# A change to a kernel

A Trainium2 kernel in Tile for eight cores. Each change is traced through the code before it is run; then its result is given, and at the end why.

## The inputs

From the reference program:

~~~python
D_MODEL = 1024
BATCH = 1
SEQ = 1024
DEPTH = 1
N_HEADS = 8
HEAD_DIM = 64
N_KV_HEADS = 2
GROUP = N_HEADS // N_KV_HEADS
ATTN_WIDTH = N_HEADS * HEAD_DIM
KV_WIDTH = 2 * N_KV_HEADS * HEAD_DIM
N_NSA_BRANCHES = 3
CMP_BLOCK = 32
CMP_STRIDE = 16
CMP_HIDDEN = 64
SEL_BLOCK = 64
SEL_TOP_N = 16
WINDOW = 512
Q_BLOCK = 128
POOL_GROUPS = 4
POOL_GROUP_DIM = 128
POOL_WIDTH = POOL_GROUPS * POOL_GROUP_DIM
POOL_WINDOWS = (2, 4, 8, 16)
N_MIXERS = 2
D_FF = 4 * D_MODEL
IN_WIDTH = ATTN_WIDTH + N_NSA_BRANCHES * KV_WIDTH + N_NSA_BRANCHES * N_HEADS + POOL_WIDTH + N_MIXERS * D_MODEL
EPS = 1e-6
NEG = -1e30
FORCE = 1e6
kernel_name = "nsa_pool_gated_hybrid"
_drawn_inputs = setup_float32
def setup_float32(seed: int = 0) -> dict:
    key = jax.random.key(0)
    ks = jax.random.split(key, 16)
    def nrm(k, shape, fan_in):
        return jax.random.normal(k, shape, jnp.float32) * (fan_in ** -0.5)
    def gain(k, shape):
        return 1.0 + 0.02 * jax.random.normal(k, shape, jnp.float32)
    return {
        "x": jax.random.normal(ks[0], (BATCH, SEQ, D_MODEL), jnp.float32),
        "norm1_g": gain(ks[1], (DEPTH, D_MODEL)),
        "w_in": nrm(ks[2], (DEPTH, D_MODEL, IN_WIDTH), D_MODEL),
        "cmp_pe": 0.02 * jax.random.normal(ks[3], (DEPTH, 2, CMP_BLOCK, HEAD_DIM), jnp.float32),
        "cmp_w1": nrm(ks[4], (DEPTH, 2, CMP_BLOCK, HEAD_DIM, CMP_HIDDEN), CMP_BLOCK * HEAD_DIM),
        "cmp_w2": nrm(ks[5], (DEPTH, 2, CMP_HIDDEN, HEAD_DIM), CMP_HIDDEN),
        "w_attn_proj": nrm(ks[6], (DEPTH, ATTN_WIDTH, D_MODEL), ATTN_WIDTH),
        "w_pool": nrm(ks[7], (DEPTH, POOL_GROUPS, POOL_GROUP_DIM, POOL_GROUP_DIM), POOL_GROUP_DIM),
        "pool_scale": gain(ks[8], (DEPTH, POOL_WIDTH)),
        "w_pool_proj": nrm(ks[9], (DEPTH, POOL_WIDTH, D_MODEL), POOL_WIDTH),
        "w_out": nrm(ks[10], (DEPTH, D_MODEL, D_MODEL), D_MODEL),
        "norm2_g": gain(ks[11], (DEPTH, D_MODEL)),
        "w_ff1": nrm(ks[12], (DEPTH, D_MODEL, D_FF), D_MODEL),
        "w_ff2": nrm(ks[13], (DEPTH, D_FF, D_MODEL), D_FF),
        "final_g": gain(ks[14], (D_MODEL,)),
    }
def setup_float32(seed=0):
    import zlib
    import numpy as np
    out = dict(_drawn_inputs(seed))
    spreads = {}
    factors = {'norm1_g': 4.742,
     'cmp_pe': 200.0,
     'pool_scale': 18.338,
     'norm2_g': 13.312,
     'final_g': 23.653}
    for name, (base, spread) in spreads.items():
        noise = np.random.default_rng([zlib.crc32(name.encode()), seed]).standard_normal(out[name].shape)
        drawn = base * np.exp(spread * noise) if base else spread * noise
        out[name] = __import__('jax').numpy.asarray(drawn.astype(out[name].dtype))
    for name, factor in factors.items():
        out[name] = (out[name] * factor).astype(out[name].dtype)
    return out
def setup_inputs():
    return {k: jnp.asarray(v).astype(jnp.bfloat16) for k, v in setup_float32(0).items()}
~~~

## The kernel

This version passes the check below. Parts that the changes do not touch are left out, as marked.

~~~python
from concourse import mybir
import concourse.bass as bass
from concourse.kernels.custom_comms.operand import DstId, remote_transfer
from concourse.libnrt import (
    TRN2_NUM_CORES_PER_NODE as NODE,
    PhysicalAddress,
    get_dma_mask_from_physical,
    logical_to_physical_core_id,
)
BF = mybir.dt.bfloat16
F32 = mybir.dt.float32
ALU = mybir.AluOpType
ACT = mybir.ActivationFunctionType
AX = mybir.AxisListType
ALL = [list(range(8))]
NEGM = -1e30
def input_shard_spec():
    return {"x": (None, ("core_a", "core_b", "hbm"), None)}
def kernel(tc, ins, outs):
    nc = tc.nc
    x_d = ins["x"][0]
    w_in_d = ins["w_in"][0].rearrange("(ko p) c -> p ko c", p=128)
    out_d = outs[0][0]
    from contextlib import ExitStack
    with ExitStack() as es:
        sb = es.enter_context(tc.sbuf_pool(name="sb", bufs=1))
        wp = es.enter_context(tc.sbuf_pool(name="wp", bufs=5))
        pb = es.enter_context(tc.psum_pool(name="pb", bufs=2))
        pm = es.enter_context(tc.psum_pool(name="pm", bufs=2))
        po = es.enter_context(tc.psum_pool(name="po", bufs=1))
        pf = es.enter_context(tc.psum_pool(name="pf", bufs=1))
        e1s = es.enter_context(ExitStack())
        e1 = e1s.enter_context(tc.sbuf_pool(name="e1", bufs=1))
        def big():
            return pb.tile([128, 1024], F32, name="big")
        def mm1(dt=F32):
            if dt == BF:
                return pm.tile([128, 1024], BF, name="mm1")
            return pm.tile([128, 512], F32, name="mm1")
        def one(pool, name, dt=F32):
            return pool.tile([128, 1024 if dt == BF else 512], dt, name=name)
        chain = []
        gate = []
        def sync_dep(inst, on, why):
            tc.add_manual_dep(inst.ins, on.ins.name,
                              mybir.DependencyInfo(mybir.DependencyClass.Sync, mybir.DependencyReason.DATA),
                              reason=why)
        def load(out, in_, depth=2):
            i = nc.sync.dma_start(out=out, in_=in_)
            if len(chain) >= depth:
                sync_dep(i, chain[-depth], "load pacing")
            if gate:
                sync_dep(i, gate.pop(), "exchange first")
            chain.append(i)
            return i
# ... lines 56 to 58 left out
        zeros = sb.tile([128, 512], BF, name="zeros")
        nc.vector.memset(zeros[:], 0.0)
        warm = sb.tile([128, 1], F32, name="warm")
        nc.scalar.activation(warm[:], zeros[:, 0:1], ACT.Tanh)
        x_sb = sb.tile([128, 1024], BF, name="x_sb")
        nc.sync.dma_start(out=x_sb[:], in_=x_d)
        gv = e1.tile([20, 128], BF, name="gv")
        nc.sync.dma_start(out=gv[0:8, :], in_=ins["norm1_g"][0].rearrange("(a b) -> a b", b=128))
        wa = e1.tile([128, 8, 1304], BF, name="wa")
        for c0, c1 in ((768, 1152), (0, 256), (256, 512), (512, 768), (1152, 1304)):
            load(wa[:, :, c0:c1], w_in_d[:, :, c0:c1], depth=9)
        nc.sync.dma_start(out=gv[8:16, :], in_=ins["norm2_g"][0].rearrange("(a b) -> a b", b=128))
        nc.sync.dma_start(out=gv[16:20, :], in_=ins["pool_scale"][0].rearrange("(a b) -> a b", b=128))
        pe_sb = e1.tile([32, 2, 64], BF, name="pe_sb")
        nc.sync.dma_start(out=pe_sb[:], in_=ins["cmp_pe"][0].rearrange("b l d -> l b d"))
        wpi = sb.tile([128, 8, 512], BF, name="wpi")
        w1 = sb.tile([128, 32, 64], BF, name="w1")
        w2 = sb.tile([128, 64], BF, name="w2")
        w1v = ins["cmp_w1"][0].rearrange("b l d h -> b d l h")
        def keep_warm(n):
            t = big()
            for _ in range(n):
                nc.tensor.matmul(t[:, 0:512], lhsT=zeros[:, 0:128], rhs=zeros[:], start=True, stop=True)
        keep_warm(4)
        ident = sb.tile([128, 128], BF, name="ident")
        ones = sb.tile([128, 128], BF, name="ones")
        mhalf = sb.tile([128, 1], F32, name="mhalf")
        ii = e1.tile([128, 8, 2], F32, name="ii")
        aug = e1.tile([128, 3, 8, 64], BF, name="aug")
        ci = e1.tile([1, 2, 64], F32, name="ci")
        cib = e1.tile([1, 2, 64], BF, name="cib")
        caug = e1.tile([64, 64], BF, name="caug")
        QKt = sb.tile([128, 8, 400], BF, name="QKt")
        QK = QKt[:, :, 0:384].rearrange("p r (a b) -> p r a b", a=3)
        KC = sb.tile([128, 64], BF, name="KC")
        Tsend = e1.tile([64, 8, 400], BF, name="Tsend")
        Ts = Tsend[:, :, 0:384].rearrange("p r (a b) -> p r a b", a=3)
        Csend = e1.tile([128, 8, 128], BF, name="Csend")
        Nsend = e1.tile([128, 8, 134], BF, name="Nsend")
        C = sb.tile([128, 8, 128], BF, name="C")
        N = sb.tile([128, 8, 134], BF, name="N")
        nc.vector.memset(aug[:], 0.0)
        nc.gpsimd.memset(ones[:], 1.0)
        nc.gpsimd.iota(ii[:, :, 0], pattern=[[128, 8]], base=0, channel_multiplier=0,
                       allow_small_or_imprecise_dtypes=True)
        nc.gpsimd.iota(ii[:, :, 1], pattern=[[0, 8]], base=0, channel_multiplier=1,
                       allow_small_or_imprecise_dtypes=True)
        nc.gpsimd.affine_select(out=ident[:], in_=ones[:], pattern=[[-1, 128]], compare_op=ALU.is_equal,
                                fill=0.0, base=0, channel_multiplier=1)
        nc.vector.tensor_scalar(aug[:, 0, :, 2:4], ii[:], -1.0, None, op0=ALU.mult)
        nc.vector.tensor_copy(aug[:, 1, :, 0:2], ii[:])
# ... lines 110 to 112 left out
            nc.vector.memset(aug[:, k, :, 2:4], 1.0)
            nc.vector.memset(aug[:, k, :, 32 + 8 * (k - 1):40 + 8 * (k - 1)], 1.0)
        nc.gpsimd.memset(mhalf[:], -0.5)
        nc.gpsimd.memset(Tsend[:, :, 384:400], 0.0)
        for s in range(8):
            nc.gpsimd.memset(Tsend[:, s, 384:385], 2.0 ** -(s + 1))
            c = 384 + s if s else 393
            nc.gpsimd.memset(Tsend[:, s, c:c + 1], 1.0)
        augT = []
        for k in range(3):
            t = one(po, "ops", BF) if k == 2 else mm1(BF)
            tv = t[:].rearrange("p (a b) -> p a b", a=8)
            for j in range(8):
                nc.tensor.transpose(tv[64:128, j, :], aug[:, k, j, :], ident[:])
            augT.append(tv)
        gT = sb.tile([128, 20], F32, name="gT")
        sq = e1.tile([128, 1024], BF, name="sq_junk")
        ss = e1.tile([128, 2], F32, name="ss_n1")
        nc.scalar.activation(sq[:, 0:512], x_sb[:, 0:512], ACT.Square, scale=1.0 / 32, accum_out=ss[:, 0:1])
        nc.vector.scalar_tensor_tensor(sq[:, 512:1024], x_sb[:, 512:1024], 1.0 / 1024, x_sb[:, 512:1024],
                                       op0=ALU.mult, op1=ALU.mult, accum_out=ss[:, 1:2])
        rs1 = e1.tile([128, 1], F32, name="rs_n1")
        nc.vector.tensor_scalar(rs1[:], ss[:, 0:1], ss[:, 1:2], 1e-6, op0=ALU.add, op1=ALU.add)
        nc.gpsimd.tensor_tensor(rs1[:], rs1[:], mhalf[:], op=ALU.pow)
        nc.scalar.copy(QK[64:128, :, 2, :], augT[2][64:128])
        nc.vector.tensor_copy(QK[64:128, :, 0, :], augT[0][64:128])
        xs = e1.tile([128, 1024], BF, name="xs_n1")
        nc.vector.tensor_scalar(xs[:], x_sb[:], rs1[:], None, op0=ALU.mult)
        hT = sb.tile([128, 8, 128], BF, name="hT_n1")
        tg = mm1(BF)
        nc.tensor.transpose(tg[:, 0:8], gv[0:8, :], ident[0:8, 0:8])
        keep_warm(1)
        ta = pb.tile([128, 2048], BF, name="big")[:, 0:640].rearrange("p (a b) -> p a b", a=5)
        tb = one(pf, "fill", BF)[:, 0:384].rearrange("p (a b) -> p a b", a=3)
        for k in range(8):
            nc.tensor.transpose(ta[:, k, :] if k < 5 else tb[:, k - 5, :], xs[:, k * 128:(k + 1) * 128], ident[:])
        nc.vector.tensor_copy(gT[:, 0:8], tg[:, 0:8])
        nc.vector.tensor_tensor(hT[:, 0:5, :], ta, gT[:, 0:5].unsqueeze(2).to_broadcast([128, 5, 128]), op=ALU.mult)
        for k in range(5, 8):
            nc.scalar.activation(hT[:, k, :], tb[:, k - 5, :], ACT.Copy, scale=gT[:, k:k + 1])
        nc.vector.tensor_copy(QK[64:128, :, 1, :], augT[1][64:128])
        nc.gpsimd.memset(Nsend[:], 1.0)
        nc.gpsimd.iota(ci[:, 0, :], pattern=[[128, 8], [0, 8]], base=0, channel_multiplier=0,
                       allow_small_or_imprecise_dtypes=True)
        nc.gpsimd.iota(ci[:, 1, :], pattern=[[0, 8], [16, 8]], base=31, channel_multiplier=0,
                       allow_small_or_imprecise_dtypes=True)
        nc.gpsimd.tensor_copy(cib[:], ci[:])
        nc.gpsimd.memset(caug[:], 0.0)
        nc.gpsimd.memset(caug[:, 2:4], 1.0)
        tri = sb.tile([128, 128], BF, name="tri")
        nc.gpsimd.affine_select(out=tri[:], in_=zeros[:, 0:128], pattern=[[-1, 128]], compare_op=ALU.is_ge,
                                fill=NEGM, base=0, channel_multiplier=1)
        edg = sb.tile([128, 128], BF, name="edg")
        nc.gpsimd.affine_select(out=edg[:], in_=zeros[:, 0:128], pattern=[[1, 128]], compare_op=ALU.is_gt,
                                fill=NEGM, base=0, channel_multiplier=-1)
        dsel = sb.tile([128, 8], BF, name="dsel")
        nc.gpsimd.memset(dsel[:], 0.0)
        for b in range(2):
            nc.gpsimd.affine_select(out=dsel[96:112, :], in_=dsel[96:112, :], pattern=[[-1, 8]],
                                    compare_op=ALU.not_equal, fill=1.0, base=-8 * b, channel_multiplier=1)
        cmask = sb.tile([64, 1024], BF, name="cmask")
        for b in range(2):
            nc.gpsimd.affine_select(out=cmask[:, b * 512:(b + 1) * 512], in_=zeros[0:64, :], pattern=[[1, 512]],
                                    compare_op=ALU.is_ge, fill=NEGM, base=512 * b - 31, channel_multiplier=-16)
        VC = sb.tile([128, 65], BF, name="VC")
        nc.gpsimd.memset(VC[:, 64:65], 1.0)
        mx = [sb.tile([128, 2, 8], F32, name=f"mx{i}") for i in range(4)]
        for i in range(4):
            nc.gpsimd.memset(mx[i][:], 0.0)
        def proj_T(t, n, cols):
            for k in range(8):
                nc.tensor.matmul(t[:, n * 128:(n + 1) * 128], lhsT=cols(k), rhs=hT[:, k, :],
                                 start=(k == 0), stop=(k == 7))
            return t[:, n * 128:(n + 1) * 128]
        def put(g, out, in_):
            return (nc.scalar.copy if g else nc.vector.tensor_copy)(out, in_)
        def cols(c):
            return lambda k: wa[:, k, c:c + 128]
        gth = e1.tile([128, 24], F32, name="gth")
        def proj_V(br):
            t = one(po, "ops") if br else one(pf, "fill")
            c, n = ((896, 128), (1152, 152))[br]
            for k in range(8):
                nc.tensor.matmul(t[:, 0:n], lhsT=hT[:, k, :], rhs=wa[:, k, c:c + n], start=(k == 0), stop=(k == 7))
            if br:
                nc.scalar.activation(gth[:], t[:, 128:152], ACT.Tanh, scale=0.5)
            for g in range(2):
                put(br and not g, Nsend[:, 4 * g:4 * g + 4, br * 65:br * 65 + 64],
                    t[:, g * 64:(g + 1) * 64].unsqueeze(1).to_broadcast([128, 4, 64]))
        Kc = e1.tile([64, 2, 2, 128], BF, name="Kc")
        for br in range(2):
            t = proj_T(mm1(), 0, cols(768 + 256 * br))
            for g in range(2):
                put(br, Kc[:, g, br, :], t[g * 64:g * 64 + 64])
        for g in range(2):
            nc.vector.tensor_copy(Ts[:, 4 * g:4 * g + 4, 1:3, :],
                                  Kc[:, g, :, :].unsqueeze(1).to_broadcast([64, 4, 2, 128]))
        proj_V(0)
        for a in range(2):
            t = big()
            for n in range(2):
# ... lines 214 to 219 left out
                    lastT = nc.scalar.activation(dst, tv[z * 64:z * 64 + 64], ACT.Copy, scale=0.125)
                else:
                    nc.vector.tensor_scalar(dst, tv[z * 64:z * 64 + 64], 0.125, None, op0=ALU.mult)
        Cc = e1.tile([128, 2, 128], BF, name="Cc")
        for half in range(2):
            t = proj_T(mm1(), 0, cols(512 + 128 * half))
            for g in range(2):
                put(half, Cc[half * 64:half * 64 + 64, g, :], t[g * 64:g * 64 + 64])
        for g in range(2):
            lastC = nc.vector.tensor_copy(Csend[:, 4 * g:4 * g + 4, :], Cc[:, g, :].unsqueeze(1).to_broadcast([128, 4, 128]))
        proj_V(1)
        lastN = nc.vector.tensor_scalar(Nsend[:, :, 130:133], gth[:].rearrange("p (h b) -> p h b", b=3), 0.5, 0.5,
                                        op0=ALU.mult, op1=ALU.add)
        with tc.collective(replica_groups=ALL, shared_outs=[QKt[0:64], C[:], N[:]], sems=3) as cc:
            pat = "R p S f -> S p R f"
# ... lines 235 to 240 left out
        gate.append(lastC)
        load(w1[0:64, :, :], w1v[0], depth=9)
        gate.append(lastN)
        load(w1[64:128, :, :], w1v[1], depth=9)
        load(w2[:], ins["cmp_w2"][0].rearrange("b h e -> (b h) e"), depth=9)
        for q in range(2):
            load(wpi[:, q * 4:q * 4 + 4, :], w_in_d[:, q * 4:q * 4 + 4, 1304:1816], depth=3)
        t = one(pf, "fill", BF)
        nc.tensor.transpose(t[:, 0:20], gv[:], ident[0:20, 0:20])
        nc.vector.tensor_copy(gT[:, 8:20], t[:, 8:20])
        peT = sb.tile([128, 32], BF, name="peT")
        t = one(pf, "fill", BF)
        nc.tensor.transpose(t[:, 0:32], pe_sb[:].rearrange("l b d -> l (b d)"), ident[0:32, 0:32])
        nc.vector.tensor_copy(peT[:], t[:, 0:32])
        t = one(po, "ops")
        for k in range(2):
            nc.tensor.matmul(t[0:64, k:k + 1], lhsT=cib[0:1, k, :], rhs=ones[0:1, 0:1], start=True, stop=True)
        nc.vector.tensor_copy(caug[:, 0:2], t[0:64, 0:2])
        t = one(po, "ops", BF)
        nc.tensor.transpose(t[64:128, 0:64], caug[:], ident[0:64, 0:64])
        nc.vector.tensor_copy(KC[64:128, :], t[64:128, 0:64])
        keep_warm(2)
        u = sb.tile([128, 512], BF, name="u")
        uall = sb.tile([128, 8, 512], BF, name="uall")
        uh = sb.tile([128, 512], BF, name="uh")
        def u_proj():
            t = one(pf, "fill")
            for h in range(2):
                for k in range(h * 4, h * 4 + 4):
                    nc.tensor.matmul(t[:], lhsT=hT[:, k, :], rhs=wpi[:, k, :], start=(k == 0), stop=(k == 7))
                yield
            nc.vector.tensor_copy(u[:], t[:])
            with tc.collective(replica_groups=ALL, shared_outs=[uall[96:128]], sems=1) as cc:
                cc.remote_dma_broadcast_einops(uall[96:128], u[96:128], remote_sem=cc.sems[0],
                                               repeat="R p f -> S p R f")
                cc.wait_inc(cc.sems[0], 16, acquire=[uall[96:128]])
        def halo():
            t = one(pf, "fill")
            for R in range(8):
                nc.tensor.matmul(t[96:128, :], lhsT=sel[96:128, R, :], rhs=uall[96:128, R, :], start=(R == 0),
                                 stop=(R == 7), tile_position=(96, 96))
            nc.scalar.copy(uh[96:128, :], t[96:128, :])
        WIN = (2, 4, 8, 16)
        rec = sb.tile([128, 16], BF, name="rec")
        for c in range(16):
            nc.gpsimd.memset(rec[:, c:c + 1], 1.0 / (c + 1))
        bms = sb.tile([128, 4, 128], BF, name="bms")
        bm0 = sb.tile([128, 4, 16], BF, name="bm0")
        bhs = sb.tile([128, 4, 128], BF, name="bhs")
        for g, w in enumerate(WIN):
# ... lines 291 to 299 left out
            nc.gpsimd.memset(bhs[96:128, g, :], 1.0 / w)
            nc.gpsimd.affine_select(out=bhs[96:128, g, :], in_=bhs[96:128, g, :], pattern=[[-1, 128]],
                                    compare_op=ALU.is_ge, fill=0.0, base=w - 1 - 32, channel_multiplier=1)
        two = sb.tile([128, 128], BF, name="two")
        nc.gpsimd.tensor_scalar(two[:], ident[:], 2.0, None, op0=ALU.mult)
        nc.gpsimd.tensor_tensor(bm0[:], bm0[:], bms[:, :, 0:16], op=ALU.subtract)
        self_ = sb.tile([128, 9], F32, name="self_")
        sel = sb.tile([128, 8, 32], BF, name="sel")
        def select():
            for b in range(2):
                nc.vector.tensor_copy(self_[b * 64:b * 64 + 64, :], QKt[0:64, 0, 385:394])
            nc.vector.scalar_tensor_tensor(bms[:, :, 0:16], bm0[:], self_[:, 8:9], bms[:, :, 0:16], op0=ALU.mult,
                                           op1=ALU.add)
            nc.vector.tensor_tensor(sel[96:128], ident[96:128, 96:128].unsqueeze(1).to_broadcast([32, 8, 32]),
                                    self_[96:128, 0:8].unsqueeze(2).to_broadcast([32, 8, 32]), op=ALU.mult)
        wpl = sb.tile([128, 4, 128], BF, name="wpl")
        wpp = sb.tile([128, 4, 1024], BF, name="wpp")
        wap = sb.tile([128, 4, 1024], BF, name="wap")
        wmg = []
        for m in (1, 0):
            w = wp.tile([128, 8, 1024], BF, name="wbig")
            for q in range(4):
                c = 1816 + m * 1024 + q * 256
                load(w[:, :, q * 256:(q + 1) * 256], w_in_d[:, :, c:c + 256])
            wmg.append(w)
            if m:
                load(wpl[:], ins["w_pool"][0].rearrange("g c d -> c g d"))
                for q in range(2):
                    load(wpp[:, q * 2:q * 2 + 2, :],
                         ins["w_pool_proj"][0].rearrange("(g c) d -> c g d", c=128)[:, q * 2:q * 2 + 2, :])
        for q in range(2):
            load(wap[:, q * 2:q * 2 + 2, :],
                 ins["w_attn_proj"][0].rearrange("(g c) d -> c g d", c=128)[:, q * 2:q * 2 + 2, :])
        def load_big(src_fn, name="wbig"):
            w = wp.tile([128, 8, 1024], BF, name=name)
            for q in range(4):
                load(w[:, q * 2:(q + 1) * 2, :], src_fn(q))
            return w
        wo = load_big(lambda q: ins["w_out"][0].rearrange("(ko p) c -> p ko c", p=128)[:, q * 2:q * 2 + 2, :])
        f1v = ins["w_ff1"][0].rearrange("(ko p) c -> p ko c", p=128)
        f2v = ins["w_ff2"][0].rearrange("(j p) c -> p j c", p=128)
        wf1 = [load_big(lambda q, m=m: f1v[:, q * 2:q * 2 + 2, m * 1024:(m + 1) * 1024]) for m in range(4)]
        fg = sb.tile([128, 1024], BF, name="fg")
        load(fg[:], ins["final_g"][:].unsqueeze(0).to_broadcast([128, 1024]))
        wf2 = [wp.tile([128, 8, 1024], BF, name="wbig") for _ in range(4)]
        for h in range(2):
            for m in range(4):
                for q in range(2):
                    load(wf2[m][:, q * 4:q * 4 + 4, h * 512:(h + 1) * 512],
                         f2v[:, m * 8 + q * 4:m * 8 + q * 4 + 4, h * 512:(h + 1) * 512])
        e1s.close()
        e2s = es.enter_context(ExitStack())
        e2 = e2s.enter_context(tc.sbuf_pool(name="e2", bufs=1, reuse_waits="tile"))
        Cf = C[:].rearrange("p r t -> p (r t)")
        hg = e2.tile([128, 64], BF, name="hg")
        nc.vector.memset(hg[:, 63:64], 0.0)
        peb = sb.tile([128, 1], F32, name="peb")
        def compress():
            t = one(po, "ops")
            for b in range(2):
                p = slice(b * 64, b * 64 + 64)
                for l in range(32):
                    nc.tensor.matmul(t[p, 64:65], lhsT=w1[p, l, :], rhs=peT[p, l:l + 1], start=(l == 0), stop=(l == 31))
            nc.vector.tensor_copy(peb[:], t[:, 64:65])
            t = one(po, "ops")
            for l in range(32):
                for b in range(2):
                    p = slice(b * 64, b * 64 + 64)
                    nc.tensor.matmul(t[p, 0:63], lhsT=w1[p, l, :], rhs=Cf[p, l:l + 993:16], start=(l == 0),
                                     stop=(l == 31))
            hx = e2.tile([128, 64], F32, name="hx")
            nc.scalar.activation(hx[:, 0:63], t[:, 0:63], ACT.Identity, bias=peb[:])
            yield
            h2_ = e2.tile([128, 64], F32, name="h2_")
            nc.vector.tensor_tensor(h2_[:, 0:63], hx[:, 0:63], hx[:, 0:63], op=ALU.mult)
            nc.vector.tensor_scalar(h2_[:, 0:63], h2_[:, 0:63], 0.044715, 1.0, op0=ALU.mult, op1=ALU.add)
            nc.vector.tensor_tensor(h2_[:, 0:63], h2_[:, 0:63], hx[:, 0:63], op=ALU.mult)
            nc.scalar.activation(h2_[:, 0:63], h2_[:, 0:63], ACT.Tanh, scale=0.7978845608028654)
            yield
            nc.vector.scalar_tensor_tensor(hg[:, 0:63], h2_[:, 0:63], 1.0, hx[:, 0:63], op0=ALU.add, op1=ALU.mult)
            yield
            t = one(po, "ops")
            nc.tensor.matmul(t[0:64, 0:64], lhsT=w2[0:64, :], rhs=hg[0:64, :], start=True, stop=True)
            t2 = mm1()
            for z in range(2):
                nc.tensor.matmul(t2[z * 64:z * 64 + 64, 64:128], lhsT=hg[64:128, :], rhs=w2[64:128, :], start=True,
                                 stop=True)
            nc.scalar.activation(KC[0:64, :], t[0:64, 0:64], ACT.Copy, scale=0.5)
            nc.scalar.activation(VC[:, 0:64], t2[:, 64:128], ACT.Copy, scale=0.5)
            yield
        slope = sb.tile([128, 1], F32, name="slope")
        nc.vector.tensor_copy(slope[64:68, :], QKt[0:4, 0, 384:385])
        nc.vector.tensor_scalar(QK[64:68, :, 0, :], QK[64:68, :, 0, :], slope[64:68, :], None, op0=ALU.mult)
        KR = 128
        o_all = sb.tile([128, 8, 64], BF, name="o_all")
        ocw = e2.tile([128, 8, 64], F32, name="ocw")
        def cmp_attn():
            S = big()
            for i in range(8):
                sl = S[:, i * 64:(i + 1) * 64]
                nc.tensor.matmul(sl, lhsT=QK[0:68, i, 0, :], rhs=KC[0:68, :], start=True, stop=False)
                nc.tensor.matmul(sl, lhsT=cmask[:, i * 128:(i + 1) * 128], rhs=ident[0:64, 0:64], start=False,
                                 stop=True)
            Sv = S[:, 0:512].rearrange("p (a b) -> p a b", a=8)
            mc = e2.tile([128, 8], F32, name="mc")
            nc.vector.tensor_reduce(mc[:], Sv, axis=AX.X, op=ALU.max)
            nc.vector.tensor_scalar(mc[:], mc[:], -1e20, None, op0=ALU.max)
            sc = e2.tile([128, 8, 64], F32, name="sc")
            nc.vector.tensor_tensor(sc[:], Sv, mc[:].unsqueeze(2).to_broadcast([128, 8, 64]), op=ALU.subtract)
            Pc = e2.tile([128, 512], BF, name="Pc")
            nc.scalar.activation(Pc[:], sc[:].rearrange("p a b -> p (a b)"), ACT.Exp)
            yield
            yield
            yield
            t = mm1(BF)
            for a in range(4):
                nc.tensor.transpose(t[:, a * 128:(a + 1) * 128], Pc[:, a * 128:(a + 1) * 128], ident[:])
            PcT = e2.tile([128, 4, 128], BF, name="PcT")
            nc.vector.tensor_copy(PcT[:].rearrange("p a b -> p (a b)"), t[:, 0:512])
            yield
            ob = [big()[:, 0:512].rearrange("p (a b) -> p a b", a=4) for _ in range(2)]
            for i in range(8):
                z = i % 2
                nc.tensor.matmul(ob[z][:, i // 2, 0:65], lhsT=PcT[z * 64:z * 64 + 64, i // 2, :],
                                 rhs=VC[z * 64:z * 64 + 64, :], start=True, stop=True)
            rc = e2.tile([128, 8], F32, name="rc")
            for z in range(2):
                nc.vector.tensor_scalar(rc[:, z::2], ob[z][:, :, 64], 1e-30, None, op0=ALU.max)
            nc.vector.reciprocal(rc[:], rc[:])
            nc.vector.tensor_tensor(rc[:], rc[:], N[:, :, 130], op=ALU.mult)
            for z in range(2):
                nc.vector.tensor_tensor(ocw[:, z::2, :], ob[z][:, :, 0:64],
                                        rc[:, z::2].unsqueeze(2).to_broadcast([128, 4, 64]), op=ALU.mult)
        def max_pass(hf):
            for jj in range(2):
                i = hf * 2 + jj
                for br in range(2):
                    k0 = 0 if br == 0 else max(0, i - 4)
                    S = big()
                    n = i + 1 - k0
                    for c0 in range(0, n, 4):
                        cn = min(4, n - c0)
                        last = c0 + cn == n
                        edge = br == 1 and c0 == 0 and i >= 4
                        nc.tensor.matmul(S[:, c0 * 128:(c0 + cn) * 128], lhsT=QK[0:KR, i, 0, :],
                                         rhs=QK[0:KR, k0 + c0:k0 + c0 + cn, 1 + br, :], start=True,
                                         stop=not (last or edge))
                        if last:
                            nc.tensor.matmul(S[:, (n - 1) * 128:n * 128], lhsT=ident[:], rhs=tri[:], start=False,
                                             stop=not edge)
                        if edge:
                            nc.tensor.matmul(S[:, 0:128], lhsT=ident[:], rhs=edg[:], start=False, stop=True)
                    nc.vector.tensor_reduce(mx[hf][:, br, i:i + 1], S[:, 0:n * 128], axis=AX.X, op=ALU.max)
                    yield
            nm = sb.tile([128, 16], BF, name=f"nm{hf}")
            nc.vector.tensor_scalar(nm[:], mx[hf][:].rearrange("p a b -> p (a b)"), -1e20, -1.0, op0=ALU.max,
                                    op1=ALU.mult)
            t = mm1(BF)
            nc.tensor.transpose(t[96:112, 0:128], nm[:], ident[:], tile_position=(0, 96))
            nc.vector.tensor_tensor(
                QK[96:112, hf * 2:hf * 2 + 2, 0, :],
                t[96:112, 0:128].unsqueeze(1).to_broadcast([16, 2, 128]),
                dsel[96:112, hf * 2:hf * 2 + 2].unsqueeze(2).to_broadcast([16, 2, 128]), op=ALU.mult)
            yield
        wsum = []
        last_pv = [None]
        def exp_pass(hf):
            q_lo = hf * 2
            got = []
            for br in range(2):
# ... lines 470 to 483 left out
                P = e2.tile([128, len(banks) * 512], BF, name=f"P{hf}{br}")
                where = {}
                for b0, bk in enumerate(banks):
                    S = mm1()
# ... lines 488 to 517 left out
            rl = e2.tile([128, 2, 2], F32, name=f"rl{hf}")
            nc.vector.reciprocal(rl[:], ov[:, :, :, 64])
            nc.vector.tensor_tensor(rl[:], rl[:], N[:, q_lo:q_lo + 2, 131:133], op=ALU.mult)
            wt = e2.tile([128, 2, 2, 64], F32, name=f"wt{hf}")
# ... lines 522 to 525 left out
            last_pv[0] = pv
        def flush(eng=nc.vector):
            while wsum:
                q_lo, wt = wsum.pop(0)
                eng.tensor_tensor(o_all[:, q_lo:q_lo + 2, :], wt[:, :, 0, :], ocw[:, q_lo:q_lo + 2, :],
                                        op=ALU.add)
        th = sb.tile([128, 2, 8, 128], BF, name="th")
        def merge_gate(m, c4):
            t = one(pf, "fill")
            for c in range(4):
                for k in range(8):
                    nc.tensor.matmul(t[:, c * 128:(c + 1) * 128],
                                     lhsT=wmg[1 - m][:, k, (c4 * 4 + c) * 128:(c4 * 4 + c + 1) * 128],
                                     rhs=hT[:, k, :], start=(k == 0), stop=(k == 7))
                yield
            nc.scalar.activation(th[:, m, c4 * 4:c4 * 4 + 4, :].rearrange("p a b -> p (a b)"), t[:], ACT.Tanh,
                                 scale=0.5)
        bb = sb.tile([128, 8, 128], BF, name="bb")
        def pool_branch():
            halo()
            yield
            t = one(pf, "fill")
            for g in range(4):
                nc.tensor.matmul(t[:, g * 128:(g + 1) * 128], lhsT=u[:, g * 128:(g + 1) * 128], rhs=bms[:, g, :],
                                 start=True, stop=False)
                nc.tensor.matmul(t[:, g * 128:(g + 1) * 128], lhsT=uh[96:128, g * 128:(g + 1) * 128], rhs=bhs[96:128, g, :],
                                 start=False, stop=True, tile_position=(96, 0))
            yield
            pT = sb.tile([128, 4, 128], BF, name="pT")
            nc.vector.tensor_copy(pT[:].rearrange("p a b -> p (a b)"), t[:])
            t = one(pf, "fill")
            for g in range(4):
                nc.tensor.matmul(t[:, g * 128:(g + 1) * 128], lhsT=wpl[:, g, :], rhs=pT[:, g, :], start=True, stop=True)
            yield
            yp = sb.tile([128, 4, 128], BF, name="yp")
            nc.vector.tensor_tensor(yp[:], t[:].rearrange("p (a b) -> p a b", a=4),
                                    gT[:, 16:20].unsqueeze(2).to_broadcast([128, 4, 128]), op=ALU.mult)
            for q in range(2):
                t = one(pf, "fill")
                for c in range(4):
                    for g in range(4):
                        nc.tensor.matmul(t[:, c * 128:(c + 1) * 128], lhsT=wpp[:, g, (q * 4 + c) * 128:(q * 4 + c + 1) * 128],
                                         rhs=yp[:, g, :], start=(g == 0), stop=(g == 3))
                yield
                nc.vector.scalar_tensor_tensor(bb[:, q * 4:q * 4 + 4, :], th[:, 1, q * 4:q * 4 + 4, :], 1.0,
                                               t[:].rearrange("p (a b) -> p a b", a=4), op0=ALU.add, op1=ALU.mult)
        def run(*streams):
            streams = [iter(x) for x in streams]
            while streams:
                for x in list(streams):
                    if next(x, run) is run:
                        streams.remove(x)
        def some(x, n):
            for _ in range(n):
                if next(x, run) is run:
                    return
                yield
        def fillers():
            yield from u_proj()
            yield from merge_gate(1, 0)
            yield from merge_gate(1, 1)
            yield from pool_branch()
            yield from merge_gate(0, 0)
            yield from merge_gate(0, 1)
        fill = fillers()
        m = [max_pass(q) for q in range(4)]
        run(some(m[0], 4))
        run(some(m[1], 2))
        run(m[0])
        run(m[1], exp_pass(0))
        select()
        run(m[2], exp_pass(1), compress())
        run(m[3], exp_pass(2), cmp_attn(), some(fill, 3))
        flush()
        run(exp_pass(3))
        flush()
        om = sb.tile([128, 8, 64], BF, name="om")
        with tc.collective(replica_groups=ALL, shared_outs=[om[:]], sems=1) as cc:
            cc.remote_dma_broadcast_einops(om[:], o_all[:], remote_sem=cc.sems[0], rearrange="R p S f -> S p R f")
            cc.wait_inc(cc.sems[0], 16, acquire=[om[:]])
        e2s.close()
        lt = es.enter_context(tc.sbuf_pool(name="lt", bufs=1, reuse_waits="tile"))
        run(fill)
        order.close()
        oT = lt.tile([128, 4, 128], BF, name="oT")
        t = mm1(BF)
        tv = t[:, 0:512].rearrange("p (a b) -> p a b", a=4)
        omf = om[:].rearrange("p a b -> p (a b)")
        for g in range(4):
            nc.tensor.transpose(tv[:, g, :], omf[:, g * 128:(g + 1) * 128], ident[:])
        nc.vector.tensor_copy(oT[:], tv)
        yT = lt.tile([128, 8, 128], BF, name="yT")
        for q in range(2):
            t = mm1()
            tv = t[:].rearrange("p (a b) -> p a b", a=4)
            for c in range(4):
                for g in range(4):
                    nc.tensor.matmul(tv[:, c, :], lhsT=wap[:, g, (q * 4 + c) * 128:(q * 4 + c + 1) * 128],
                                     rhs=oT[:, g, :], start=(g == 0), stop=(g == 3))
            ya = lt.tile([128, 4, 128], BF, name=f"ya{q}")
# ... lines 626 to 635 left out
        x2 = lt.tile([128, 1024], F32, name="x2")
        x2b = lt.tile([128, 1024], BF, name="x2b")
# ... lines 638 to 642 left out
        h2T = lt.tile([128, 8, 128], BF, name="h2T")
        ta = mm1(BF)[:, 0:512].rearrange("p (a b) -> p a b", a=4)
        tb = [mm1(BF)[:, 0:256].rearrange("p (a b) -> p a b", a=2),
              pb.tile([128, 2048], BF, name="big")[:, 0:256].rearrange("p (a b) -> p a b", a=2)]
# ... lines 647 to 656 left out
        def sumsq(src, n, out, eng):
            sq = lt.tile([128, 512], BF, name="sqj")
            if eng is nc.scalar:
                nc.scalar.activation(sq[:, 0:n], src, ACT.Square, scale=1.0 / 32, accum_out=out)
            else:
                nc.vector.scalar_tensor_tensor(sq[:, 0:n], src, 1.0 / 1024, src, op0=ALU.mult, op1=ALU.mult,
                                               accum_out=out)
        ss2 = lt.tile([128, 2], F32, name="ss2")
        r2 = lt.tile([128, 1], F32, name="r2")
# ... lines 666 to 669 left out
        fT = lt.tile([128, 32, 128], BF, name="fT")
        for j4 in range(8):
# ... lines 672 to 679 left out
            fr = lt.tile([128, 512], BF, name=f"fr{j4 % 2}")
# ... lines 681 to 684 left out
        x3 = lt.tile([128, 1024], F32, name="x3")
        ss3 = lt.tile([128, 4], F32, name="ss3")
        PC = ((0, 512), (512, 896), (896, 1024))
        xg = [lt.tile([128, c1 - c0], BF, name=f"xg{c0}") for c0, c1 in PC]
        ssum = lt.tile([128, 1], F32, name="ssum")
# ... lines 690 to 704 left out
        ev = lt.tile([128, 8, 1024], BF, name="ev")
        evs = lt.tile([128, 8], F32, name="evs")
# ... lines 707 to 709 left out
        with tc.collective(replica_groups=ALL, shared_outs=[ev[:], evs[:]], sems=3) as cc:
            for arm in tc.SwitchCoreId([mybir.EngineType.Pool], n=NODE if nodes[0] == nodes[1] else 4 * NODE):
# ... lines 712 to 715 left out
                if r:
                    pa = PhysicalAddress.from_phys(phys[lg - r])
                    def to0(h, src, dst):
                        return remote_transfer(dst_ids=[DstId(rid=pa.rid, pnc=pa.pnc)], dma_engine_mask=masks[r],
                                               remote_sem=cc.sems[h].sem, src=src, dst=dst)
# ... lines 721 to 734 left out
        ob = wp.tile([128, 8, 1024], BF, name="wbig")
# ... lines 736 to 743 left out
~~~

## The check

Each version is built for the chip and then run in the instruction-level simulator with its race detector on. The run must end, and the outputs must be finite and agree with the reference within bounds. A version can fail by a data race, a semaphore race, a deadlock, NaN or inf, wrong values, a read of memory that it has not written, or a refusal by the build. The simulator fills memory that was never written with NaN and refuses most reads of bytes that still belong to an earlier tile. Tile gives a tile its slot at its first write; tiles of one tag take their slots in the order in which the code first writes them, while other ready work may be reordered; a deadlock over slots is found when the kernel is built.

## Change 1, to the kernel above

~~~diff
--- before.py
+++ after.py
@@ -45,7 +45,7 @@
             tc.add_manual_dep(inst.ins, on.ins.name,
                               mybir.DependencyInfo(mybir.DependencyClass.Sync, mybir.DependencyReason.DATA),
                               reason=why)
-        def load(out, in_, depth=2):
+        def load(out, in_, depth=4):
             i = nc.sync.dma_start(out=out, in_=in_)
             if len(chain) >= depth:
                 sync_dep(i, chain[-depth], "load pacing")
@@ -113,18 +113,27 @@
             nc.vector.memset(aug[:, k, :, 2:4], 1.0)
             nc.vector.memset(aug[:, k, :, 32 + 8 * (k - 1):40 + 8 * (k - 1)], 1.0)
         nc.gpsimd.memset(mhalf[:], -0.5)
+        nc.gpsimd.iota(ci[:, 0, :], pattern=[[128, 8], [0, 8]], base=0, channel_multiplier=0,
+                       allow_small_or_imprecise_dtypes=True)
+        nc.gpsimd.iota(ci[:, 1, :], pattern=[[0, 8], [16, 8]], base=31, channel_multiplier=0,
+                       allow_small_or_imprecise_dtypes=True)
+        nc.gpsimd.tensor_copy(cib[:], ci[:])
+        nc.gpsimd.memset(caug[:], 0.0)
+        nc.gpsimd.memset(caug[:, 2:4], 1.0)
         nc.gpsimd.memset(Tsend[:, :, 384:400], 0.0)
         for s in range(8):
             nc.gpsimd.memset(Tsend[:, s, 384:385], 2.0 ** -(s + 1))
             c = 384 + s if s else 393
             nc.gpsimd.memset(Tsend[:, s, c:c + 1], 1.0)
         augT = []
-        for k in range(3):
+        def aug_T(k):
             t = one(po, "ops", BF) if k == 2 else mm1(BF)
             tv = t[:].rearrange("p (a b) -> p a b", a=8)
             for j in range(8):
                 nc.tensor.transpose(tv[64:128, j, :], aug[:, k, j, :], ident[:])
             augT.append(tv)
+        aug_T(0)
+        aug_T(1)
         gT = sb.tile([128, 20], F32, name="gT")
         sq = e1.tile([128, 1024], BF, name="sq_junk")
         ss = e1.tile([128, 2], F32, name="ss_n1")
@@ -134,31 +143,24 @@
         rs1 = e1.tile([128, 1], F32, name="rs_n1")
         nc.vector.tensor_scalar(rs1[:], ss[:, 0:1], ss[:, 1:2], 1e-6, op0=ALU.add, op1=ALU.add)
         nc.gpsimd.tensor_tensor(rs1[:], rs1[:], mhalf[:], op=ALU.pow)
-        nc.scalar.copy(QK[64:128, :, 2, :], augT[2][64:128])
+        nc.scalar.copy(QK[64:128, :, 1, :], augT[1][64:128])
         nc.vector.tensor_copy(QK[64:128, :, 0, :], augT[0][64:128])
         xs = e1.tile([128, 1024], BF, name="xs_n1")
         nc.vector.tensor_scalar(xs[:], x_sb[:], rs1[:], None, op0=ALU.mult)
         hT = sb.tile([128, 8, 128], BF, name="hT_n1")
-        tg = mm1(BF)
+        tg = one(po, "ops", BF)
         nc.tensor.transpose(tg[:, 0:8], gv[0:8, :], ident[0:8, 0:8])
-        keep_warm(1)
         ta = pb.tile([128, 2048], BF, name="big")[:, 0:640].rearrange("p (a b) -> p a b", a=5)
         tb = one(pf, "fill", BF)[:, 0:384].rearrange("p (a b) -> p a b", a=3)
         for k in range(8):
             nc.tensor.transpose(ta[:, k, :] if k < 5 else tb[:, k - 5, :], xs[:, k * 128:(k + 1) * 128], ident[:])
+        aug_T(2)
         nc.vector.tensor_copy(gT[:, 0:8], tg[:, 0:8])
         nc.vector.tensor_tensor(hT[:, 0:5, :], ta, gT[:, 0:5].unsqueeze(2).to_broadcast([128, 5, 128]), op=ALU.mult)
         for k in range(5, 8):
             nc.scalar.activation(hT[:, k, :], tb[:, k - 5, :], ACT.Copy, scale=gT[:, k:k + 1])
-        nc.vector.tensor_copy(QK[64:128, :, 1, :], augT[1][64:128])
+        nc.vector.tensor_copy(QK[64:128, :, 2, :], augT[2][64:128])
         nc.gpsimd.memset(Nsend[:], 1.0)
-        nc.gpsimd.iota(ci[:, 0, :], pattern=[[128, 8], [0, 8]], base=0, channel_multiplier=0,
-                       allow_small_or_imprecise_dtypes=True)
-        nc.gpsimd.iota(ci[:, 1, :], pattern=[[0, 8], [16, 8]], base=31, channel_multiplier=0,
-                       allow_small_or_imprecise_dtypes=True)
-        nc.gpsimd.tensor_copy(cib[:], ci[:])
-        nc.gpsimd.memset(caug[:], 0.0)
-        nc.gpsimd.memset(caug[:, 2:4], 1.0)
         tri = sb.tile([128, 128], BF, name="tri")
         nc.gpsimd.affine_select(out=tri[:], in_=zeros[:, 0:128], pattern=[[-1, 128]], compare_op=ALU.is_ge,
                                 fill=NEGM, base=0, channel_multiplier=1)
@@ -207,7 +209,6 @@
         for g in range(2):
             nc.vector.tensor_copy(Ts[:, 4 * g:4 * g + 4, 1:3, :],
                                   Kc[:, g, :, :].unsqueeze(1).to_broadcast([64, 4, 2, 128]))
-        proj_V(0)
         for a in range(2):
             t = big()
             for n in range(2):
@@ -220,6 +221,7 @@
                     lastT = nc.scalar.activation(dst, tv[z * 64:z * 64 + 64], ACT.Copy, scale=0.125)
                 else:
                     nc.vector.tensor_scalar(dst, tv[z * 64:z * 64 + 64], 0.125, None, op0=ALU.mult)
+        proj_V(0)
         Cc = e1.tile([128, 2, 128], BF, name="Cc")
         for half in range(2):
             t = proj_T(mm1(), 0, cols(512 + 128 * half))
@@ -227,7 +229,14 @@
                 put(half, Cc[half * 64:half * 64 + 64, g, :], t[g * 64:g * 64 + 64])
         for g in range(2):
             lastC = nc.vector.tensor_copy(Csend[:, 4 * g:4 * g + 4, :], Cc[:, g, :].unsqueeze(1).to_broadcast([128, 4, 128]))
+        t = one(pf, "fill")
+        for k in range(2):
+            nc.tensor.matmul(t[0:64, k:k + 1], lhsT=cib[0:1, k, :], rhs=ones[0:1, 0:1], start=True, stop=True)
+        nc.vector.tensor_copy(caug[:, 0:2], t[0:64, 0:2])
         proj_V(1)
+        t = one(pf, "fill", BF)
+        nc.tensor.transpose(t[64:128, 0:64], caug[:], ident[0:64, 0:64])
+        nc.vector.tensor_copy(KC[64:128, :], t[64:128, 0:64])
         lastN = nc.vector.tensor_scalar(Nsend[:, :, 130:133], gth[:].rearrange("p (h b) -> p h b", b=3), 0.5, 0.5,
                                         op0=ALU.mult, op1=ALU.add)
         with tc.collective(replica_groups=ALL, shared_outs=[QKt[0:64], C[:], N[:]], sems=3) as cc:
@@ -245,21 +254,6 @@
         load(w2[:], ins["cmp_w2"][0].rearrange("b h e -> (b h) e"), depth=9)
         for q in range(2):
             load(wpi[:, q * 4:q * 4 + 4, :], w_in_d[:, q * 4:q * 4 + 4, 1304:1816], depth=3)
-        t = one(pf, "fill", BF)
-        nc.tensor.transpose(t[:, 0:20], gv[:], ident[0:20, 0:20])
-        nc.vector.tensor_copy(gT[:, 8:20], t[:, 8:20])
-        peT = sb.tile([128, 32], BF, name="peT")
-        t = one(pf, "fill", BF)
-        nc.tensor.transpose(t[:, 0:32], pe_sb[:].rearrange("l b d -> l (b d)"), ident[0:32, 0:32])
-        nc.vector.tensor_copy(peT[:], t[:, 0:32])
-        t = one(po, "ops")
-        for k in range(2):
-            nc.tensor.matmul(t[0:64, k:k + 1], lhsT=cib[0:1, k, :], rhs=ones[0:1, 0:1], start=True, stop=True)
-        nc.vector.tensor_copy(caug[:, 0:2], t[0:64, 0:2])
-        t = one(po, "ops", BF)
-        nc.tensor.transpose(t[64:128, 0:64], caug[:], ident[0:64, 0:64])
-        nc.vector.tensor_copy(KC[64:128, :], t[64:128, 0:64])
-        keep_warm(2)
         u = sb.tile([128, 512], BF, name="u")
         uall = sb.tile([128, 8, 512], BF, name="uall")
         uh = sb.tile([128, 512], BF, name="uh")
@@ -318,35 +312,35 @@
         wmg = []
         for m in (1, 0):
             w = wp.tile([128, 8, 1024], BF, name="wbig")
-            for q in range(4):
-                c = 1816 + m * 1024 + q * 256
-                load(w[:, :, q * 256:(q + 1) * 256], w_in_d[:, :, c:c + 256])
+            for q in range(8):
+                c = 1816 + m * 1024 + (q // 2) * 256
+                k = q % 2 * 4
+                load(w[:, k:k + 4, (q // 2) * 256:(q // 2 + 1) * 256], w_in_d[:, k:k + 4, c:c + 256])
             wmg.append(w)
             if m:
                 load(wpl[:], ins["w_pool"][0].rearrange("g c d -> c g d"))
-                for q in range(2):
-                    load(wpp[:, q * 2:q * 2 + 2, :],
-                         ins["w_pool_proj"][0].rearrange("(g c) d -> c g d", c=128)[:, q * 2:q * 2 + 2, :])
-        for q in range(2):
-            load(wap[:, q * 2:q * 2 + 2, :],
-                 ins["w_attn_proj"][0].rearrange("(g c) d -> c g d", c=128)[:, q * 2:q * 2 + 2, :])
+                for q in range(4):
+                    load(wpp[:, q:q + 1, :],
+                         ins["w_pool_proj"][0].rearrange("(g c) d -> c g d", c=128)[:, q:q + 1, :])
+        for q in range(4):
+            load(wap[:, q:q + 1, :], ins["w_attn_proj"][0].rearrange("(g c) d -> c g d", c=128)[:, q:q + 1, :])
         def load_big(src_fn, name="wbig"):
             w = wp.tile([128, 8, 1024], BF, name=name)
-            for q in range(4):
-                load(w[:, q * 2:(q + 1) * 2, :], src_fn(q))
+            for q in range(8):
+                load(w[:, q:q + 1, :], src_fn(q))
             return w
-        wo = load_big(lambda q: ins["w_out"][0].rearrange("(ko p) c -> p ko c", p=128)[:, q * 2:q * 2 + 2, :])
+        wo = load_big(lambda q: ins["w_out"][0].rearrange("(ko p) c -> p ko c", p=128)[:, q:q + 1, :])
         f1v = ins["w_ff1"][0].rearrange("(ko p) c -> p ko c", p=128)
         f2v = ins["w_ff2"][0].rearrange("(j p) c -> p j c", p=128)
-        wf1 = [load_big(lambda q, m=m: f1v[:, q * 2:q * 2 + 2, m * 1024:(m + 1) * 1024]) for m in range(4)]
+        wf1 = [load_big(lambda q, m=m: f1v[:, q:q + 1, m * 1024:(m + 1) * 1024]) for m in range(4)]
         fg = sb.tile([128, 1024], BF, name="fg")
         load(fg[:], ins["final_g"][:].unsqueeze(0).to_broadcast([128, 1024]))
         wf2 = [wp.tile([128, 8, 1024], BF, name="wbig") for _ in range(4)]
         for h in range(2):
             for m in range(4):
-                for q in range(2):
-                    load(wf2[m][:, q * 4:q * 4 + 4, h * 512:(h + 1) * 512],
-                         f2v[:, m * 8 + q * 4:m * 8 + q * 4 + 4, h * 512:(h + 1) * 512])
+                for q in range(4):
+                    load(wf2[m][:, q * 2:q * 2 + 2, h * 512:(h + 1) * 512],
+                         f2v[:, m * 8 + q * 2:m * 8 + q * 2 + 2, h * 512:(h + 1) * 512])
         e1s.close()
         e2s = es.enter_context(ExitStack())
         e2 = e2s.enter_context(tc.sbuf_pool(name="e2", bufs=1, reuse_waits="tile"))
@@ -530,8 +524,9 @@
                 eng.tensor_tensor(o_all[:, q_lo:q_lo + 2, :], wt[:, :, 0, :], ocw[:, q_lo:q_lo + 2, :],
                                         op=ALU.add)
         th = sb.tile([128, 2, 8, 128], BF, name="th")
+        late_fill = [lambda: one(pf, "fill")]
         def merge_gate(m, c4):
-            t = one(pf, "fill")
+            t = late_fill[0]()
             for c in range(4):
                 for k in range(8):
                     nc.tensor.matmul(t[:, c * 128:(c + 1) * 128],
@@ -544,7 +539,7 @@
         def pool_branch():
             halo()
             yield
-            t = one(pf, "fill")
+            t = late_fill[0]()
             for g in range(4):
                 nc.tensor.matmul(t[:, g * 128:(g + 1) * 128], lhsT=u[:, g * 128:(g + 1) * 128], rhs=bms[:, g, :],
                                  start=True, stop=False)
@@ -553,7 +548,7 @@
             yield
             pT = sb.tile([128, 4, 128], BF, name="pT")
             nc.vector.tensor_copy(pT[:].rearrange("p a b -> p (a b)"), t[:])
-            t = one(pf, "fill")
+            t = late_fill[0]()
             for g in range(4):
                 nc.tensor.matmul(t[:, g * 128:(g + 1) * 128], lhsT=wpl[:, g, :], rhs=pT[:, g, :], start=True, stop=True)
             yield
@@ -561,7 +556,7 @@
             nc.vector.tensor_tensor(yp[:], t[:].rearrange("p (a b) -> p a b", a=4),
                                     gT[:, 16:20].unsqueeze(2).to_broadcast([128, 4, 128]), op=ALU.mult)
             for q in range(2):
-                t = one(pf, "fill")
+                t = late_fill[0]()
                 for c in range(4):
                     for g in range(4):
                         nc.tensor.matmul(t[:, c * 128:(c + 1) * 128], lhsT=wpp[:, g, (q * 4 + c) * 128:(q * 4 + c + 1) * 128],
@@ -580,25 +575,38 @@
                 if next(x, run) is run:
                     return
                 yield
+        def late(n, x):
+            for _ in range(n):
+                yield
+            yield from x
         def fillers():
-            yield from u_proj()
             yield from merge_gate(1, 0)
             yield from merge_gate(1, 1)
+            select()
             yield from pool_branch()
             yield from merge_gate(0, 0)
             yield from merge_gate(0, 1)
         fill = fillers()
+        u_in = u_proj()
         m = [max_pass(q) for q in range(4)]
         run(some(m[0], 4))
         run(some(m[1], 2))
+        t = one(pf, "fill", BF)
+        nc.tensor.transpose(t[:, 0:20], gv[:], ident[0:20, 0:20])
+        nc.vector.tensor_copy(gT[:, 8:20], t[:, 8:20])
+        peT = sb.tile([128, 32], BF, name="peT")
+        t = one(pf, "fill", BF)
+        nc.tensor.transpose(t[:, 0:32], pe_sb[:].rearrange("l b d -> l (b d)"), ident[0:32, 0:32])
+        nc.vector.tensor_copy(peT[:], t[:, 0:32])
         run(m[0])
         run(m[1], exp_pass(0))
-        select()
-        run(m[2], exp_pass(1), compress())
-        run(m[3], exp_pass(2), cmp_attn(), some(fill, 3))
+        run(m[2], exp_pass(1), compress(), late(2, u_in))
+        run(u_in)
+        run(m[3], exp_pass(2), cmp_attn(), late(2, some(fill, 2)))
         flush()
-        run(exp_pass(3))
+        run(exp_pass(3), late(1, some(fill, 6)))
         flush()
+        late_fill[0] = mm1
         om = sb.tile([128, 8, 64], BF, name="om")
         with tc.collective(replica_groups=ALL, shared_outs=[om[:]], sems=1) as cc:
             cc.remote_dma_broadcast_einops(om[:], o_all[:], remote_sem=cc.sems[0], rearrange="R p S f -> S p R f")
~~~

### Trace

1. Hunks in order.
- `load` default depth goes from 2 to 4 and paces the sync-queue loads.
- `ci`, `cib` and `caug` setup on gpsimd moves earlier.
- The `augT` loop becomes `aug_T(k)`, with k=2 built after the x transposes. Tag `ops` (po, one slot) and `mm1` (two slots) are touched.
- The QK row copies swap: ScalarE now writes index 1, VectorE index 2 later. `tg` moves from `mm1` to `ops`, and one `keep_warm` goes.
- `proj_V(0)` moves after the Q projection (`fill`).
- The `cib` matmuls and `caug` transpose move before the exchange, from `ops` to `fill`.
- The block with the `gv` and `pe_sb` transposes leaves its place, and `keep_warm(2)` goes with it.
- Weight loads are cut finer (`wbig`, `wpp`, `wap`).
- `late_fill`, `late`, `u_in` and a moved `select()` reorder the fillers. The `gv` and `pe_sb` transposes return after `run(some(m[1], 2))`.

2. Load pieces. For `wmg`, q=0 gives columns 0:256, k 0:4. q=3 gives columns 256:512, k 4:8. q=7 gives 768:1024, k 4:8. All 8 by 1024 is covered once, and the source column `1816 + m*1024 + (q//2)*256` agrees. `load_big` writes `w[:, q:q+1, :]` for q 0..7, with sources `f1v[:, q:q+1, ...]` and `w_out` rows q. `wpp` and `wap` cover four rows, and `wf2` covers 2q:2q+2 for q 0..3. Shapes match.

3. Pacing. A load waits on `chain[-depth]`, always an earlier load on the same queue, so these edges cannot form a cycle by themselves. `wbig` has five slots: two wmg, wo, wf1[0], wf1[1]. wf1[2] waits for the m=1 gate weight, which `merge_gate(1, 1)` releases. That gate needs only `hT` and weights already loaded ahead of wf1[2]. wf1[3] waits for the m=0 gates, run in `run(fill)`, and these precede any feed-forward use. No cycle.

4. `ops` with one slot. `tg` is written by a transpose. `aug_T(2)` then asks for `ops`, and its eight transposes stand in the code before `nc.vector.tensor_copy(gT[:, 0:8], tg[:, 0:8])`. Does the slot wait block its own release? The copy needs only `tg`, on VectorE, and the PE work that fills `ta` and `tb` precedes `aug_T(2)`. The copy can run while the PE waits. Closed by that copy. `proj_V(1)` next takes `ops` after the QK index 2 copy reads `augT[2]`.

5. `augT` indices. Calls 0, 1, 2 append in order. `augT[1]` and `augT[0]` are read before `aug_T(2)`, and `augT[2]` after it. The third `mm1` tile is now the K projection, and it waits for the QK index 0 or 1 copy. Both copies are independent of it.

6. `caug`. gpsimd memsets write all 64 columns and set 2:4 to 1. VectorE writes 0:2 from `t[0:64, 0:2]`. The two matmuls use `start=True` in one bank: the second clears bits only, and per the Trainium skill's PSUM page the data stays, with no accumulation wanted. The transpose into partitions 64:128 feeds `KC[64:128, :]`. In `fill`, the sequence is `tb`, `proj_V(0)`, the `cib` tile, the transpose tile, and each has its reader before the next one is written. Operands are legal, and `ones` is written far earlier.

7. Fillers by hand. `late(2, u_in)` idles twice, then `u_proj` yields twice and ends with the collective. m[2] has five yields (four max reductions and one at the end), so `u_in` has the room to finish, and `run(u_in)` covers the rest. `some(fill, 2)` emits c=0,1 of merge_gate(1,0). `some(fill, 6)` emits c=2,3, its tanh, and four chunks of merge_gate(1,1). Then `late_fill[0] = mm1`. `run(fill)` resumes with the tanh, `select()` and `pool_branch`.
`u_proj` closes its `fill` tile before merge_gate(1,0) takes the slot. exp_pass is partly left out, so its tags cannot be checked fully.

8. `select()` after `e2s.close()`. It reads `QKt`, `bm0`, `ident` and writes `self_`, `bms`, `sel`: all are `sb` tiles. `halo` reads `sel` and `uall`, also `sb`. `mm1` tiles in `pool_branch` are read one after the other, so two slots suffice.

9. The moved transposes. `nc.tensor.transpose(t[:, 0:20], gv[:], ident[0:20, 0:20])` and the one on `pe_sb` now stand after `run(some(m[1], 2))`. Who owns those bytes there? `gv = e1.tile([20, 128], ...)` and `pe_sb = e1.tile([32, 2, 64], ...)` belong to pool `e1`. `e1s.close()` is executed before `e2` is opened, which is long before the `run` calls. Earlier, both reads stood before that close, so the close marked the end of every e1 use. No printed line moves either tile to `sb`.

10. What takes the bytes? `e2` is entered directly after the close with `reuse_waits="tile"`, so it is meant to occupy the freed range. `hg = e2.tile([128, 64], BF, ...)` is its first tile, and `nc.vector.memset(hg[:, 63:64], 0.0)` is traced right after. `gv` is the first e1 tile written. If both pools begin at one base, hg's column 63 is bytes 126:128 of a `gv` row, which is 256 bytes long. `ocw` at 2048 bytes per partition and the P tiles reach further over e1's range.

11. Could a late accessor still hold the release? Within an open pool, step 4 shows a slot held for a reader traced later. If the close behaves like that, hg waits for the PE transpose of `gv`. That transpose needs only `fill`, `ident` and the loaded `gv`, and the max passes before it use `big`, `QK`, `tri`, `ident` and `mx`, no e2 tile, so it would run rather than deadlock. But the close is an explicit end of the pool in the code, and the accesses known then do not include these two. No printed line ties hg's write to a transpose traced later. The reads therefore use tiles whose memory has been given to another pool.

12. The consequence is met at the first transpose: its source covers all 128 columns of 20 rows, though `gT[:, 8:20]` keeps only rows 8:20. The simulator tracks ownership of bytes, and the read of `gv` or `pe_sb` would be a read of another tile's bytes. A builder check on a closed pool is the alternative.

13. Weighing. Load slicing, `ops`, filler ordering and `select` close. The remaining fault is the use of `gv` and `pe_sb` after `e1s.close()`. The forecast is a refusal of a stale-tile read. The residual chance is that the release follows the later accessors, as considered in step 11.

Verdict before the run: it reads memory that it has not written, or goes out of bounds (chance of passing: 23 in 100).

### Result

The version deadlocked.

~~~text
concourse.bass_interp.DeadlockException: Deadlock detected!
Tile wbig_549 (needed by I-550, InstDMACopy from kernel.py::49) is waiting for a slot of tag 'wbig' (without tag= or offset=, a tile's tag is its name) of pool 'wp' (bufs=5); all of that tag's slots are held by wbig_495, wbig_509, wbig_522, wbig_531, wbig_540.
If the tiles on a line above must be live at the same time, raise bufs= for their tag or give some of them another tag.
Core 0, ins I-554, InstDMACopy from kernel.py::49 deadlocked waiting for instruction I-550, InstDMACopy from kernel.py::49 to complete in instruction I-554
Core 0, ins I-555, InstDMACopy from kernel.py::49 deadlocked waiting for instruction I-551, InstDMACopy from kernel.py::49 to complete in instruction I-555
Core 0, ins I-561, InstDMACopy from kernel.py::49 deadlocked waiting for instruction I-550, InstDMACopy from kernels/tile_own
~~~

## Trying a fix

Step 9 found the late `gv` and `pe_sb` transposes. Likely VectorE's `hg` memset waits for them while they stand behind max passes needing VectorE; gates then never free `wbig_495`, so `wbig_549` and I-550 wait, then I-554. The message is cut. Moving them before `e1s.close()` costs no SBUF.

~~~diff
--- before.py
+++ after.py
@@ -342,4 +342,11 @@
                     load(wf2[m][:, q * 2:q * 2 + 2, h * 512:(h + 1) * 512],
                          f2v[:, m * 8 + q * 2:m * 8 + q * 2 + 2, h * 512:(h + 1) * 512])
+        t = one(pf, "fill", BF)
+        nc.tensor.transpose(t[:, 0:20], gv[:], ident[0:20, 0:20])
+        nc.vector.tensor_copy(gT[:, 8:20], t[:, 8:20])
+        peT = sb.tile([128, 32], BF, name="peT")
+        t = one(pf, "fill", BF)
+        nc.tensor.transpose(t[:, 0:32], pe_sb[:].rearrange("l b d -> l (b d)"), ident[0:32, 0:32])
+        nc.vector.tensor_copy(peT[:], t[:, 0:32])
         e1s.close()
         e2s = es.enter_context(ExitStack())
@@ -592,11 +599,4 @@
         run(some(m[0], 4))
         run(some(m[1], 2))
-        t = one(pf, "fill", BF)
-        nc.tensor.transpose(t[:, 0:20], gv[:], ident[0:20, 0:20])
-        nc.vector.tensor_copy(gT[:, 8:20], t[:, 8:20])
-        peT = sb.tile([128, 32], BF, name="peT")
-        t = one(pf, "fill", BF)
-        nc.tensor.transpose(t[:, 0:32], pe_sb[:].rearrange("l b d -> l (b d)"), ident[0:32, 0:32])
-        nc.vector.tensor_copy(peT[:], t[:, 0:32])
         run(m[0])
         run(m[1], exp_pass(0))
~~~

Both readers now precede the close, so every access to `e1` is traced before `hg` takes its bytes, and no `e2` write depends on a later max pass. The two `fill` tiles are each read before the next one, and no tile is added. The left-out lines of `exp_pass` may use `fill` or `ops`; a clash with the moved `u_in` could then be a second deadlock. That is the main remaining risk. Chance of passing: 72 in 100.

The patched version passed the check.

The pass confirms that reading `gv` and `pe_sb` before `e1s.close()` cures the deadlock. It does not confirm the order on VectorE, which the try gave as likely and which rests partly on left-out lines, and the version was not run on a chip. The feared clash of `u_in` with `exp_pass` did not arise. The patch gives up one part of the change, the later place of the two transposes. The printed code shows no other read of an `e1` tile after the close.

## Why change 1 failed

The rule that decides is a tile's lifetime: its release depends on all its accessors, and a tile that takes over its bytes waits for that release. It applies here because `e2` opens directly after `e1s.close()` and takes over its bytes. In the starting kernel both transposes stood before the close, so no `e2` write depended on work traced after it. `wbig_549` is `wf1[2]`, and it waits for `wbig_495`, the first gate weight, whose last readers are the matmuls of `merge_gate(1, 1)`. The message, which is cut, names only the `wbig` tiles and the loads. The path from the `e1` release to that gate, and the `e2` write that closes the cycle, are therefore inferred from the code and from the patch that passed.

On a chip. The build stops while the instructions are being ordered, so no program exists and nothing reaches a chip.

The trace in hindsight. Steps 9 and 10 reached the right lines; step 11 misjudged the outcome. It says "the accesses known then do not include these two" and that the transpose "would run rather than deadlock". The first is false: releases are generated from all accessors, so the late transposes still hold `gv` and `pe_sb`. The stale read forecast in step 12 therefore does not arise, because the new owner waits. The second was judged from the transpose's own operands and the max passes before it, without following what else is queued behind the `e2` tiles.

Step 3 rightly said that `wf1[2]` waits for `merge_gate(1, 1)`, but its "That gate needs only `hT` and weights already loaded" and its "No cycle" are false. They left out that the gates' `fill` tiles come after those of the two transposes and of `u_proj`. Step 13 took a release that follows the later accessors as the chance of passing, where that release brought the deadlock. The printed order of close, `e2` opening, late transposes and gates pointed to waiting rather than to stale data. The patched version keeps the new filler order and the finer loads, and it passes.

To carry over. When a change moves a read or a write of a tile past the close of its pool, and a later pool reuses the bytes, treat the late access as delaying the new owner, and check for a deadlock before expecting stale data.
